# A change to a kernel

A Trainium2 kernel in Tile. Each change is traced through the code before it is run; then its result is given, and at the end why.

## The inputs

From the reference program:

~~~python
D_MODEL = 2048
BATCH = 1
SEQ = 512
DEPTH = 1
DEC_BATCH = 1
DEC_SEQ = 64
PAST_LEN = 128
CHUNK = 64
MIX_W = D_MODEL
ATT_W = MIX_W // 2
SSM_W = MIX_W // 4
POOL_W = MIX_W - ATT_W - SSM_W
N_HEADS = 16
HEAD_DIM = ATT_W // N_HEADS
N_PREV_CHUNKS = 8
PREV_ROWS = N_PREV_CHUNKS * CHUNK
BAND_ROWS = PREV_ROWS + CHUNK
REL_CLIP = 256
SSM_GC = 16
SSM_GROUPS = SSM_W // SSM_GC
SSM_STATE = 64
DT_MIN = 1e-3
DT_MAX = 1e-1
POOL_WINDOWS = (2, 4, 8, 16)
POOL_GROUP_W = POOL_W // len(POOL_WINDOWS)
POOL_HIST = max(POOL_WINDOWS) - 1
IN_COLS = 4 * ATT_W + 2 * SSM_W + 2 * POOL_W
IN_SPLITS = (ATT_W, 2 * ATT_W, 3 * ATT_W, 4 * ATT_W, 4 * ATT_W + SSM_W,
             4 * ATT_W + 2 * SSM_W, 4 * ATT_W + 2 * SSM_W + POOL_W)
EPS = 1e-6
NEG_INF = -1e30
kernel_name = 'hymba_streaming_encoder_step'
~~~

The reference program's inputs, by name, type and shape:

~~~text
x_prompt: float32 [1, 512, 2048]
x_sample: float32 [1, 64, 2048]
c_prompt: float32 [1, 2048]
c_sample: float32 [1, 2048]
cache_k: float32 [1, 1, 128, 16, 64]
cache_v: float32 [1, 1, 128, 16, 64]
state_ssm_re: float32 [1, 1, 32, 64]
state_ssm_im: float32 [1, 1, 32, 64]
state_pool: float32 [1, 1, 15, 512]
norm_g: float32 [1, 2048]
w_ada: float32 [1, 2048, 6144]
b_ada: float32 [1, 6144]
w_in: float32 [1, 2048, 6144]
rel_bias: float32 [1, 16, 513]
ssm_a_re: float32 [1, 32, 64]
ssm_a_im: float32 [1, 32, 64]
ssm_log_dt: float32 [1, 32]
ssm_b_re: float32 [1, 32, 64, 16]
ssm_b_im: float32 [1, 32, 64, 16]
ssm_c_re: float32 [1, 32, 16, 64]
ssm_c_im: float32 [1, 32, 16, 64]
ssm_d: float32 [1, 32, 16]
w_glu: float32 [1, 512, 1024]
b_glu: float32 [1, 1024]
w_pool: float32 [1, 4, 128, 128]
pool_scale: float32 [1, 512]
branch_norm_g: float32 [1, 2048]
w_out: float32 [1, 2048, 2048]
final_norm_g: float32 [2048]
~~~

## The kernel

This version passes the check below. Parts that the changes do not touch are left out, as marked.

~~~python
import math
from contextlib import ExitStack
import concourse.bass as bass
import concourse.tile as tile
from concourse import mybir
from concourse._compat import with_exitstack
from concourse.masks import make_identity
F32 = mybir.dt.float32
F32R = mybir.dt.float32r
I32 = mybir.dt.int32
AF = mybir.ActivationFunctionType
ALU = mybir.AluOpType
PSUM = bass.MemoryType.PSUM
D = 2048
NP = 512
NS = 64
# ... lines 17 to 22 stand in the diff
EXTW = 639
PW = 15 + NP + 15 + NS
WR = 3
# ... lines 26 to 32 stand in the diff
GT = (15, 11)
DISCN = 3
HELD = 3
LASTORD = (4, 0, 1, 2, 3)
LASTENG = ("PE", "DVE", "Activation")
WARM = 12
WLANE = 0
W1POS = 2
# ... lines 41 to 47 stand in the diff
    nc = tc.nc
    V, A, G, PE, SY = nc.vector, nc.scalar, nc.gpsimd, nc.tensor, nc.sync
    const = ctx.enter_context(tc.tile_pool(name="const", bufs=1))
    ckp = ctx.enter_context(tc.tile_pool(name="ckp", bufs=14))
    wp = ctx.enter_context(tc.tile_pool(name="wp", bufs=3))
    def ck(name, dt=F32, shape=(128, 4, NT)):
        return ckp.tile(list(shape), dt, tag="ck", name=name)
    def mul(o, a, b):
        V.tensor_tensor(o, a, b, op=ALU.mult)
    def add(o, a, b):
        V.tensor_tensor(o, a, b, op=ALU.add)
    def sub(o, a, b):
        V.tensor_tensor(o, a, b, op=ALU.subtract)
    def ts(o, a, s1_, s2_, op0, op1):
        V.tensor_scalar(o, a, s1_, s2_, op0=op0, op1=op1)
    def stt(o, a, s, b, op0, op1):
        V.scalar_tensor_tensor(o, in0=a, scalar=s, in1=b, op0=op0, op1=op1)
    ident = const.tile([128, 128], F32, name="ident")
    make_identity(nc, ident)
    onesr = const.tile([128, 128], F32R, name="onesr")
    V.tensor_scalar(onesr, ident, 0.0, 1.0, op0=ALU.mult, op1=ALU.add)
    ones = onesr.bitcast(F32)
    scT = const.tile([128, KT, 2], F32, name="scT")
    cTt = const.tile([128, KT, 2], F32, name="cTt")
    SY.dma_start(cTt, cT)
    A.activation(scT, cTt, AF.Silu)
    pre = const.tile([128, 1], F32, name="pre")
    A.activation(pre, ones[:, 0:1], AF.Sqrt)
    xc = [ck(f"xc{c}") for c in range(4)]
    for n in range(8):
        SY.dma_start(xc[n // 2][:, 2 * (n % 2):2 * (n % 2) + 2], xT[n])
    prm = const.tile([128, 4, KT], F32, name="prm")
    SY.dma_start(prm[:, 0], bsh)
    SY.dma_start(prm[:, 1], bsc)
    SY.dma_start(prm[:, 2], ng)
    SY.dma_start(prm[:, 3], gbr)
    ssqa = const.tile([128, NT], F32, name="ssqa")
    def rms_inv(pool, ssq, n, bias, hbias, shape, tag):
        v = pool.tile(shape, F32, tag=tag + "v", name="v")
        s = pool.tile(shape, F32, tag=tag + "s", name="s")
        ts(v, ssq, -0.5 / n, hbias, ALU.mult, ALU.add)
        if bias is None:
            A.activation(s, v, AF.Sqrt, scale=-2.0)
        else:
            A.activation(s, ssq, AF.Sqrt, scale=1.0 / n, bias=bias)
        r = pool.tile(shape, F32, tag=tag + "r", name="r")
        V.reciprocal(r, s)
        mul(s, r, r)
        mul(s, s, v)
# ... lines 97 to 116 stand in the diff
    def w_split():
        n = wstate[1]
# ... lines 119 to 127 stand in the diff
    def w_next(a):
        n = wstate[2]
        wstate[2] += 1
        while wstate[0] < min(n + 1 + WLOAD, len(wsrc)):
            w_load()
        while wstate[1] < min(n + 1 + WAHEAD, len(wsrc)):
            w_split()
        return [t.rearrange("p (a b) -> p a b", a=a) for t in wsplit.pop(n)]
    hh, hl = [], []
    st = ExitStack()
    sp = st.enter_context(tc.tile_pool(name="sp", bufs=4))
    s1 = st.enter_context(tc.tile_pool(name="s1", bufs=2))
    sc = s1.tile([128, KT, 32], F32, name="sc", bufs=1)
# ... lines 141 to 145 left out
    def load_w1(b):
        if b % 3 == 0:
            w3.append(ck("w3", F32, (128, 3, 768)))
        w = w3[-1][:, b % 3]
        SY.dma_start(w, wf1[b])
        w1t[b] = w
    def load_ada(b):
        for half in range(2):
            if b % 3 == 2:
                a = ck("adac", F32, (128, 8, 256))
# ... lines 156 to 168 left out
    V.tensor_reduce(out=eye4, in_=ident.rearrange("p (g t) -> p t g", g=4), op=ALU.add, axis=mybir.AxisListType.X)
    bg = const.tile([128, 8], F32, name="bg")
# ... lines 171 to 191 left out
        V.tensor_scalar(o, r, cf[0], None, op0=ALU.mult)
# ... lines 193 to 225 left out
        V.tensor_scalar(r0, r0, 0.5, None, op0=ALU.mult)
        mul(r2, r0, r0)
        cf = [(-1.0) ** i / math.factorial(2 * i + 1) for i in range(7, -1, -1)]
        V.tensor_scalar(sh, r2, cf[0], None, op0=ALU.mult)
# ... lines 230 to 236 left out
        V.tensor_scalar(ch_, r2, cf[0], None, op0=ALU.mult)
# ... lines 238 to 241 left out
        V.tensor_scalar(ch_, ch_, 1.0, None, op0=ALU.add)
# ... lines 243 to 283 left out
    first = ExitStack()
    first.enter_context(tc.manual_schedule(engines={getattr(mybir.EngineType, e) for e in ORDERED}))
    pas = {}
    def ada_mm(b, half):
        if half == 0:
            pas[b] = mtile("pa")
        pa = pas[b]
        for k in range(8 * half, 8 * half + 8):
            g = k % 4
            PE.matmul(pa[32 * g:32 * g + 32, 0:256], sc[:, k], adat[b, k // 8][:, k % 8], start=(k < 4),
                      stop=(k >= KT - 4))
    def ada_sel(b):
        pa = pas.pop(b)
        S = s1.tile([128, 256], F32, tag="S", name="S", bufs=1)
        A.copy(S, pa[:, 0:256])
        for z in range(2):
            PE.transpose(pa[:, 256 + 128 * z:384 + 128 * z], S[:, 128 * z:128 * z + 128], ident)
        m4 = s1.tile([128, 4], F32, tag="m4", name="m4", bufs=4)
        V.tensor_reduce(out=m4.rearrange("p (z t) -> p z t", z=2), op=ALU.add, axis=mybir.AxisListType.X,
                        in_=pa[:, 256:512].rearrange("p (z g t) -> p z t g", z=2, g=4)[:, :, 0:2])
# ... lines 304 to 308 left out
    acc = [wp.tile([128, NT], F32, tag="wh", name="acc") for _ in range(2)]
    for n in range(16):
        xv = xc[n // 4][:, n % 4]
        if n < 2:
            A.activation(acc[n], xv, AF.Square)
        else:
            sq = wp.tile([128, NT], F32, tag=("wl", "wr")[n % 2], name="sq")
            if n == 15 and 1:
                mul(sq, xv, xv)
            else:
                A.activation(sq, xv, AF.Square)
            if n < 16:
                add(acc[n % 2], acc[n % 2], sq)
# ... lines 322 to 330 stand in the diff
        for n, a in enumerate(acc):
            PE.matmul(pss[:, t:t + 1], a[:, t0:t0 + 128], ones[:, 0:1], start=n == 0, stop=n == len(acc) - 1)
    ada_mm(0, 0)
    ada_mm(0, 1)
    r = rms_inv(s1, pss[:, 0:5], D, None, -0.5 * EPS, [128, 5], "n")
    wsp = {}
    def split_w(b):
        w = w1t.pop(b)
        wh = wp.tile([128, 768], F32R, tag="wh", name="w1h")
        A.copy(wh, w)
        wl = wp.tile([128, 768], F32R, tag="wl", name="w1l")
# ... lines 342 to 365 stand in the diff
        c, i = divmod(b, 4)
        if i == 0:
            hh.append(ck(f"hh{c}", F32R))
            hl.append(ck(f"hl{c}", F32R))
        xv = xc[c][:, i]
        hs = s1.tile([128, 64], F32, tag="hs", name="hs", bufs=3)
        parts = [(0, slice(0, NP)), (1, slice(NP, NT))]
        for t, tk in parts[::-1] if b == 0 else parts:
            stt(xv[:, tk], xv[:, tk], m4[:, 2 + t:3 + t], rstdx[:, tk], ALU.mult, ALU.mult)
            if t:
                V.tensor_scalar(hs, xv[:, NP:NT], m4[:, 1:2], None, op0=ALU.add)
        for t, tk in parts:
            A.activation(hh[c][:, i, tk], xv[:, tk], AF.Identity, bias=m4[:, t:t + 1])
        for t, tk in ((0, slice(0, NP)), (1, slice(NP, NT))):
            stt(hl[c][:, i, tk], xv[:, tk], m4[:, t:t + 1], hh[c][:, i, tk].bitcast(F32), ALU.add, ALU.subtract)
        w, wh, wl = wsp.pop(b)
        blk[b] = w, wh, wl, hs
    def first_tiles(b, fs):
        w, wh, wl, hs = blk[b]
        c, i = divmod(b, 4)
        f0, l0 = b == 0, b == KT - 1
        for f in fs:
            if f < 6:
                wsl = slice(128 * f, 128 * f + 128)
                PE.matmul(f1p[f], wh[:, wsl], hh[c][:, i, 0:NP], start=f0, stop=False)
                PE.matmul(f1p[f], wl[:, wsl], hh[c][:, i, 0:NP], start=False, stop=False)
                PE.matmul(f1p[f], wh[:, wsl], hl[c][:, i, 0:NP], start=False, stop=l0)
# ... lines 393 to 398 left out
    for b in range(KT):
# ... lines 400 to 407 left out
        if b + 1 < KT:
# ... lines 409 to 411 left out
        if b + 1 < KT:
            ada_sel(b + 1)
            modulate(b + 1)
        if b == KT - 2:
# ... lines 416 to 420 left out
        for _ in range(DISCN if b >= 2 else 0):
# ... lines 422 to 424 left out
    for _ in dg_:
        pass
    SS = ck("SS", F32, (128, 384))
    A.copy(SS[:, 0:192], fS[:, 0:192])
    V.tensor_copy(SS[:, 192:384], fS[:, 192:384])
    fT = mtile("fT")
    i2 = ident.rearrange("p (a f t) -> p f a t", a=2, f=2)
    for f in range(6):
# ... lines 433 to 462 stand in the diff
            for _ in g:
                n += 1
                while done < len(units) and done * total < n * len(units):
                    units[done]()
                    done += 1
        while done < len(units):
            units[done]()
            done += 1
# ... lines 471 to 477 stand in the diff
        SY.dma_start(Tb, bass.AP(tensor=ext.tensor, offset=ext.offset + 2 * j * EXTW,
                                 ap=[[1, 128], [EXTW, 2], [1, 512]]))
        G.memset(Tb[0:64, :, 0:64], -1e30)
        Tbs[j] = Tb
    def kv_load(j):
        kv = ck("kv", F32, (128, 2304))
        kf, vf = kv[:, 0:704], kv[:, 704:704 + NT]
        vt = kv[:, 1280:2048].rearrange("p (b d) -> p b d", b=6)
        SY.dma_start(kf[:, NP:NP + 128], ckT[j])
# ... lines 487 to 513 stand in the diff
    def att_units(j):
        kf, vf, vt = kvs[j]
        Q1, Tb = Q1s[j], Tbs[j]
        K, PT, P = {}, [], {}
        def mid():
            K1 = ap1.tile([128, 2, 704], F32R, tag="K1", name="K1")
            K2 = ap1.tile([128, 2, 704], F32R, tag="K2", name="K2")
            K[0], K[1] = K1, K2
            for h in range(2):
                a, o = halves[h]
                A.copy(K1[a, h], kf[a])
                A.copy(K1[o, h], kf[a])
                sub(K2[a, h], kf[a], K1[a, h].bitcast(F32))
# ... lines 527 to 538 stand in the diff
            nk = 128 * (i + 1) if i < 4 else 192
            if i == 0:
                pt = ck("PT", F32, (128, 2304))
                PT.append((pt[:, 0:2048].rearrange("p (k q) -> p k q", k=4),
                           pt[:, 2048:2304].rearrange("p (k q) -> p k q", k=2)))
            p = ap1.tile([128, 512], F32, tag="P", name="P", bufs=4)
            P[h, i] = p
            s4 = ap1.tile([128, 4], F32, tag="s4", name="s4", bufs=4)
            if i < 4:
                q0 = q_col(h, 128 * i)
                qs, k0 = Q1[:, q0:q0 + 128], 0
                parts = [(slice(0, 128), h, 512 - nk)]
            else:
                qs, k0 = Q1[:, NP:NP + 128], NP
                parts = [(slice(0, 64), 0, 256), (slice(64, 128), 1, 320)]
                G.memset(p[:, 192:256], 0.0)
            ps = mtile("sps", (128, len(parts), nk))
            for n, (_, g, _) in enumerate(parts):
                for z in range(2):
                    PE.matmul(ps[:, n], qs, K[z][:, g, k0:k0 + nk], start=(z == 0), stop=(z == 1))
            for n, (r, g, b0) in enumerate(parts):
                V.tensor_tensor_reduce(out=p[r, 0:nk], in0=ps[r, n], in1=Tb[r, g, ::-1][:, b0:b0 + nk], scale=1.0,
# ... lines 561 to 565 left out
        def ptrans(h, i):
# ... lines 567 to 573 left out
            dst = ptp[:, 0:nb, q0:q0 + 128] if i < 4 else pts
# ... lines 575 to 578 left out
        def av():
# ... lines 580 to 585 left out
            for b in range(2):
                for h in range(2):
                    PE.matmul(avs[64 * h:64 * h + 64], vt[:, 4 + b, 64 * h:64 * h + 64],
                              PT[0][1][:, b, 64 * h:64 * h + 64], start=(b == 0), stop=(b == 1), skip_group_check=True)
            if j % 4 == 0:
                y_att.append(ck(f"yatt{j // 4}"))
            y = y_att[j // 4][:, j % 4]
            A.copy(y[:, 0:NP], av_)
            A.copy(y[:, NP:NT], avs)
            if j == 0:
                A.activation(ssqa, y, AF.Square)
            else:
                sq = ap1.tile([128, NT], F32, tag="sq", name="sq")
# ... lines 599 to 601 left out
        units = [mid, vtr]
        for n in range(len(hi) + 3):
# ... lines 604 to 607 left out
                    ptrans(*hi[n - 3])
            units.append(unit)
        units.insert(-1, lambda: None)
        units.append(av)
        return units
    order = ExitStack()
    if MANUAL:
        order.enter_context(tc.manual_schedule(engines={mybir.EngineType.PE}))
# ... lines 616 to 652 stand in the diff
    def branch_rstd(tiles, ssq, width, out):
        v, s = tiles
        for ch in range(2):
            ps = mtile("bps", (128, HC))
            cs = slice(HC * ch, HC * ch + HC)
            PE.matmul(ps, ones, ssq[:, cs], start=True, stop=True)
            ts(v[:, cs], ps, 1.0 / width, EPS, ALU.mult, ALU.add)
        A.activation(s, v, AF.Ln)
        A.activation(out, s, AF.Exp, scale=-0.5)
        mul(s, out, out)
        stt(s, s, -0.5, v, ALU.mult, ALU.mult)
        stt(out, s, 1.5, out, ALU.add, ALU.mult)
    Mo = s5.tile([128, 4, 4, 32], F32, name="Mo")
    G.memset(Mo, 0.0)
    NCH = NT // 4
    U4 = ck("U4", F32, (128, 4, 4, NCH))
    uv = uT.rearrange("p f (j s) -> p f s j", s=4)
    def u4(q):
        for s in range(4):
            (A.copy if s % 2 else V.tensor_copy)(U4[32 * s:32 * s + 32, q], uv[32 * q:32 * q + 32, :, s])
    gT = ck("gT")
    gview = gT.rearrange("p f (j t) -> p f t j", t=4)
    def s5_units(q):
        qs = slice(4 * q, 4 * q + 4)
        t_ = {}
        def op_x():
            ER = ck("ER", F32, (128, 2304))
# ... lines 680 to 688 left out
            bb = [bc[:, z].unsqueeze(2).to_broadcast([128, 4, 4, 32]) for z in range(2)]
# ... lines 690 to 701 left out
        def op_c():
            tA, tB, bc = t_["tA"], t_["tB"], t_["bc"]
            Ct = s5.tile([128, 2, 4, 5, 32], F32, tag="Ct", name="Ct")
            pb = [p_[:, qs].unsqueeze(3).to_broadcast([128, 4, 5, 32]) for p_ in (pwr, pwi)]
# ... lines 706 to 737 left out
        def op_g(fp):
# ... lines 739 to 747 left out
            a_, b_ = tA[:, fs, 0:NCH], tB[:, fs, 0:NCH]
# ... lines 749 to 762 left out
        def op_h():
# ... lines 764 to 767 left out
            for z in range(2):
                A.copy(hfin[:, z, qs], H[:, z, :, 128])
                A.copy(hfin[:, 2 + z, qs], H[:, z, :, NCH])
                A.copy(H[:, z, :, 128], h0[:, z, qs])
                V.memset(H[:, z, :, 0], 0.0)
            t_["H"] = H
        def op_y():
            Ct, H = t_["Ct"], t_["H"]
            for fp in range(2):
                yp = mtile("yp", (128, 2, NCH))
                for f2 in range(2):
                    f = 2 * fp + f2
                    PE.matmul(yp[:, f2], Mo[:, f].rearrange("p t c -> p (t c)"), U4[:, q, f], start=True, stop=False)
                    for z in range(2):
                        PE.matmul(yp[:, f2], Ct[:, z, f, 1:5].rearrange("p t c -> p (t c)"), H[:, z, f, 0:NCH],
                                  start=False, stop=(z == 1))
                for t in range(4):
                    A.activation(gview[32 * q:32 * q + 32, 2 * fp:2 * fp + 2, t], yp[32 * t:32 * t + 32],
                                 AF.Gelu_apprx_tanh)
            if q == 3:
# ... lines 788 to 799 stand in the diff
        branch_rstd([w[:, 0:NT] for w in ptemp()], ssqa, 1024, ssqa)
# ... lines 801 to 807 stand in the diff
    psc = zp.tile([128, 4], F32, name="psc")
# ... lines 809 to 816 stand in the diff
        G.memset(e[:, 0:15], 0.0)
# ... lines 818 to 826 stand in the diff
        src = e
        step = 1
        for i in range(g + 1):
            dst = w_[i % 2]
            lo = 2 * step - 1
            add(dst[:, lo:PW], src[:, lo:PW], src[:, lo - step:PW - step])
            src = dst
            step *= 2
        return lambda: pool_out(g, wn, e, src, w_[(g + 1) % 2], wpl)
    def pool_out(g, wn, e, src, df, wpl):
        y_pool = ypool[0]
        stt(df[:, 0:NP], src[:, 15:527], 1.0 / wn, e[:, 15:527], ALU.mult, ALU.subtract)
        stt(df[:, NP:NT], src[:, 542:606], 1.0 / wn, e[:, 542:606], ALU.mult, ALU.subtract)
        tw = zp.tile([128, 16], F32, tag="tw", name="tw")
        mul(tw[:, 0:wn - 1], src[:, 15:15 + wn - 1], cinv[:, 0:wn - 1])
        sub(df[:, 0:wn - 1], tw[:, 0:wn - 1], e[:, 15:15 + wn - 1])
        return lambda: lambda: pool_mm(g, df, wpl)
    def pool_mm(g, df, wpl):
        y_pool = ypool[0]
        for chn in range(2):
            po = mtile("po", (128, HC))
            cs = slice(HC * chn, HC * chn + HC)
            PE.matmul(po, wpl, df[:, cs], start=True, stop=True)
            A.activation(y_pool[:, g, cs], po, AF.Copy, scale=psc[:, g:g + 1])
        if g == 0:
            A.activation(ssqp, y_pool[:, g], AF.Square)
        else:
            sq = zp.tile([128, NT], F32, tag="e", name="sq3")
            A.activation(sq, y_pool[:, g], AF.Square)
            add(ssqp, ssqp, sq)
        return (lambda: pool_scale) if g == 3 else None
    def pool_scale():
        y_pool = ypool[0]
# ... lines 860 to 868 stand in the diff
        u = s5_units(q)
        units += u[0:2] + late + u[2:-1]
        late = u[-1:]
    units += [lambda: None] * 2 + late
    def split_g():
        a, b = ck("gh", F32R), ck("gl", F32R)
        gg.extend((a, b))
        for f in range(4):
            A.copy(a[:, f], gT[:, f])
            sub(b[:, f], gT[:, f], a[:, f].bitcast(F32))
    gg = []
    units.append(split_g)
    units[2:2] = [att_scale]
    interleave(gens, units, S5_SPREAD)
    gh, gl = gg
    y_ssm = ck("y_ssm")
    ssqs = s5.tile([128, NT], F32, tag="X", name="ssqs")
    for f in range(4):
        wh, wl = w_next(4)
# ... lines 888 to 895 stand in the diff
            for k in range(4):
                for ws, gs, first, last in ((wh, gh, True, False), (wh, gl, False, False), (wl, gh, False, True)):
                    for chn in range(2):
                        PE.matmul(ps[chn], ws[:, k, 128 * part:128 * part + 128],
                                  gs[:, k, HC * chn:HC * chn + HC], start=(k == 0 and first), stop=(k == 3 and last))
# ... lines 901 to 907 stand in the diff
            sq = s5.tile([128, NT], F32, tag="tB", name="sq2")
            A.activation(sq, y_ssm[:, f], AF.Square)
            add(ssqs, ssqs, sq)
    def ssm_scale():
        rstd = s5.tile([128, NT], F32, tag="XT", name="rstd")
        v = s5.tile([128, NT], F32, tag="tA", name="bv")
        s = s5.tile([128, NT], F32, tag="tB", name="bs")
        branch_rstd([v, s], ssqs, 512, rstd)
        for f in range(4):
            stt(y_ssm[:, f], y_ssm[:, f], prm[:, 3, 8 + f:9 + f], rstd, ALU.mult, ALU.mult)
    yh, yl = {}, {}
    def split_y(c, src):
        a, b = ck(f"yh{c}", F32R), ck(f"yl{c}", F32R)
        yh[c], yl[c] = a, b
# ... lines 922 to 936 stand in the diff
            k = 4 * c + i
            A.copy(ysp[k][:, 0:64], src[:, i, NP:NT])
            sub(ysp[k][:, 64:128], src[:, i, NP:NT], ysp[k][:, 0:64].bitcast(F32))
    for c, src in ((0, y_att[0]), (1, y_att[1]), (3, ypool[0]), (2, y_ssm)):
        split_y(c, src)
        split_sample(c, src)
    xo = []
    for t in range(5):
        n = 128 if t < 4 else 64
        x = ck(f"xo{t}", F32, (128, D))
        SY.dma_start(x[0:n], xp[t * 128:t * 128 + n] if t < 4 else xs)
        xo.append(x)
    ssqf = fin.tile([128, 5, 5], F32, name="ssqf", bufs=1)
    gates, accs, gfs, sums, tms = {}, {}, {}, {}, {}
    def gate_units(n):
        def acc_k(kp):
            if kp == 0:
                bgt = fin.tile([128, 512], F32, tag="gf", name="bgt", bufs=1)
                SY.dma_start(bgt, bass.AP(tensor=bgate.tensor, offset=bgate.offset + 512 * n, ap=[[0, 128], [1, 512]]))
                accs[n] = [fin.tile([128, 512], F32, tag=f"acc{t}", name="acc", bufs=1) for t in range(2)] + [bgt]
            a = fin.tile([128, 2, 512], F32, tag="ada2", name="ada2", bufs=ADA2)
            SY.dma_start(a, wada_g[n, :, 2 * kp:2 * kp + 2])
# ... lines 959 to 973 left out
        def bcast(t):
            if t == 0:
                gates[n] = []
            pg = pf.tile([128, 512], F32, tag="f", name="pg2")
# ... lines 978 to 1001 left out
    def out_group(po, held):
        for kk in range(8 - held):
            wh, wl = w_next(2)
# ... lines 1005 to 1032 left out
        V.tensor_reduce(out=s_[0:m, 0:1], in_=ssqf[0:m, t, 0:3], op=ALU.add, axis=mybir.AxisListType.X)
# ... lines 1034 to 1063 left out
    ws = [w_next(2) for _ in range(HELD)]
# ... lines 1065 to 1067 left out
    with tc.manual_schedule(engines={getattr(mybir.EngineType, e) for e in LASTENG}):
        r = {}
        t0 = None
        A.activation(pre, ssqf[:, 0, 0:1], AF.Sqrt)
        for t in LASTORD[:-1]:
# ... lines 1073 to 1085 left out
            t0 = t
        poB = pf.tile([128, 512], F32, tag="f", name="poB")
        for k, i, wh, wl in steps:
            out_steps((tl,), {tl: po[tl][:, hA]}, False, k == KO[15], wh[:, :, hA], wl[:, :, hA], k, i)
        for k, i, wh, wl in steps:
# ... lines 1091 to 1116 left out
def _layout(i):
    import numpy as np
    def f32(a):
        return np.ascontiguousarray(a)
    o = {}
    o["xp"] = f32(i["x_prompt"][0])
    o["xs"] = f32(i["x_sample"][0])
    o["xT"] = f32(np.concatenate([i["x_prompt"][0], i["x_sample"][0]], axis=0).reshape(576, 8, 2, 128).transpose(1, 3, 2, 0))
    c2 = np.concatenate([i["c_prompt"], i["c_sample"]], axis=0)
    o["cT"] = f32(c2.reshape(2, 16, 128).transpose(2, 1, 0))
    wa = i["w_ada"][0].reshape(16, 128, 3, 16, 128)
    o["wada_ss"] = f32(wa[:, :, 0:2].transpose(3, 1, 0, 2, 4).reshape(16, 128, 16, 256))
    o["wada_g"] = f32(i["w_ada"][0][:, 4096:].reshape(16, 128, 4, 512).transpose(2, 1, 0, 3))
    ba = i["b_ada"][0].reshape(3, 16, 128)
    o["bsh"] = f32(ba[0].T)
    o["bsc"] = f32(ba[1].T)
# ... lines 1133 to 1145 stand in the diff
    o["cv"] = f32(i["cache_v"][0, 0].reshape(128, 8, 128))
    def gs(a):
        r = a.reshape((4, 4, 2) + a.shape[1:])
        return np.moveaxis(r, [2, 3, 1, 0], [0, 1, 2, 3])
    o["sprm"] = f32(np.stack([gs(i["ssm_a_re"][0]).reshape(128, 16), gs(i["ssm_a_im"][0]).reshape(128, 16),
                              gs(np.repeat(i["ssm_log_dt"][0][:, None], 64, axis=1)).reshape(128, 16)], axis=1))
    o["sh0"] = f32(np.stack([gs(i["state_ssm_re"][0, 0]).reshape(128, 16),
                             gs(i["state_ssm_im"][0, 0]).reshape(128, 16)], axis=1))
    for n, k in (("sbr", "ssm_b_re"), ("sbi", "ssm_b_im"), ("scr", "ssm_c_re"), ("sci", "ssm_c_im")):
# ... lines 1155 to 1157 left out
        a = gs(a).reshape(2, 64, 16, 16)
        z = np.zeros((2, 64, 16, 2, 16), a.dtype)
        for g2 in range(2):
            z[g2, :, :, g2] = a[g2]
        o[n] = z.reshape(128, 16, 32)
    o["sd"] = f32(i["ssm_d"][0].reshape(4, 4, 32).transpose(0, 2, 1).reshape(128, 4))
    wg = i["w_glu"][0].reshape(4, 128, 2, 4, 128)
    o["wglu"] = f32(wg.transpose(3, 1, 0, 2, 4).reshape(4, 128, 4, 256))
    o["bglu"] = f32(i["b_glu"][0].reshape(8, 128).T)
    o["spool"] = f32(i["state_pool"][0, 0].reshape(15, 4, 128).transpose(2, 1, 0))
    o["wpool"] = f32(i["w_pool"][0])
    o["pscale"] = f32(i["pool_scale"][0].reshape(4, 128).T)
    o["gbr"] = f32(i["branch_norm_g"][0].reshape(16, 128).T)
    ko = list(range(8)) + list(range(12, 16)) + list(range(8, 12))
# ... lines 1172 to 1178 stand in the diff
         ("v_os", (64, 8, 128)), ("ssm_o", (128, 4, 16)), ("pool_o", (128, 2, 4, 15))]
def _build(nc, arrays):
    args = []
    for name in _INS:
        a = arrays[f"in_{name}_dram"]
        args.append(nc.dram_tensor(f"in_{name}_dram", a.shape, mybir.dt.from_np(a.dtype), kind="ExternalInput").ap())
    for n, (name, shape) in enumerate(_OUTS):
        args.append(nc.dram_tensor(f"out_{n}_dram", shape, F32, kind="ExternalOutput").ap())
    with tile.TileContext(nc) as tc:
        kernel_body(tc, *args)
def _unlayout(y_p, y_s, k_o, v_op, v_os, ssm_o, pool_o):
    import numpy as np
    k = k_o.reshape(16, 64, 576).transpose(2, 0, 1)
    s = ssm_o.reshape(2, 64, 4, 4, 4).transpose(2, 4, 3, 0, 1).reshape(4, 32, 64)
    p = pool_o.transpose(1, 3, 2, 0).reshape(2, 15, 512)
    c = np.ascontiguousarray
    return (c(y_p[None]), c(y_s[None]),
            c(k[None, None, 0:512]), c(v_op.reshape(1, 1, 512, 16, 64)), c(s[None, None, 0]), c(s[None, None, 1]),
            c(p[None, None, 0]),
            c(k[None, None, 512:576]), c(v_os.reshape(1, 1, 64, 16, 64)), c(s[None, None, 2]), c(s[None, None, 3]),
            c(p[None, None, 1]))
def kernel(**inputs):
    import concourse.bacc as bacc
    from concourse.bass_utils import run_bass_kernel_spmd
# ... lines 1203 to 1207 left out
~~~

## The check

Each version is built for the chip and then run in the instruction-level simulator with its race detector on. The run must end, and the outputs must be finite and agree with the reference within bounds. A version can fail by a data race, a semaphore race, a deadlock, NaN or inf, wrong values, a read of memory that it has not written, or a refusal by the build. The simulator fills memory that was never written with NaN and refuses most reads of bytes that still belong to an earlier tile. Tile gives a tile its slot at its first write; tiles of one tag take their slots in the order in which the code first writes them, while other ready work may be reordered; a deadlock over slots is found when the kernel is built.

## Change 1, to the kernel above

~~~diff
--- before.py
+++ after.py
@@ -17,6 +17,8 @@
 NT = NP + NS
 KT = D // 128
 HC = NT // 2
+NA = 448
+NB = NT - NA
 NH = 16
 EPS = 1e-6
 MAGIC = 12582912.0
@@ -26,7 +28,11 @@
 WLOAD = 2
 WAHEAD = 2
 ADA2 = 3
-S5_SPREAD = 231
+S5_SPREAD = 320
+ATT_SPREAD = 478
+GROUPS = ([[8 + j, j, 16 + j] for j in range(2, 8)] + [[32, 33], [34, 35]] +
+          [[24 + 2 * g, 25 + 2 * g, 40 + g] for g in range(4)] + [[44, 45], [46, 47]])
+GROUPS_Z = [[36, 37], [38, 39]]
 PRE = 2
 F1CUT = ((6,), (0,), (1, 2, 3, 4, 5))
 MANUAL = 0
@@ -41,7 +47,7 @@
 SPLIT0 = 1
 ORDERED = ("PE", "SP", "DVE", "Activation")
 @with_exitstack
-def kernel_body(ctx, tc, xp, xs, xT, cT, wada_ss, wada_g, bsh, bsc, bgate, ng, wf1, wrest,
+def kernel_body(ctx, tc, xp, xs, xT, cT, wada_ss, wada_g, bsh, bsc, bgate, ng, wf1, wg3, wg2,
                                    ext, ckT, cv, sprm, sbr, sbi, scr, sci, sh0, sd, wglu, bglu,
                                    spool, wpool, pscale, gbr, wout, gfin,
                                    y_p, y_s, k_o, v_op, v_os, ssm_o, pool_o):
@@ -97,20 +103,32 @@
         stt(r, s, 1.5, r, ALU.add, ALU.mult)
         return r
     psctx = ExitStack()
-    pp = psctx.enter_context(tc.tile_pool(name="pp", bufs=2, space=PSUM))
+    pp = psctx.enter_context(tc.tile_pool(name="pp", bufs=4, space=PSUM))
     pm = psctx.enter_context(tc.tile_pool(name="pm", bufs=4, space=PSUM))
     def mtile(name, shape=(128, 512)):
         return pm.tile(list(shape), F32, tag="m", name=name)
-    wsrc = [wrest[r, :, 8 * h:8 * h + 8] for r in range(38) for h in range(2)]
+    def pjtile(name, shape=(128, 512)):
+        return pp.tile(list(shape), F32, tag="pj", name=name)
+    def group_chunks(groups, g3, g2):
+        out = []
+        for g in groups:
+            if len(g) == 3:
+                out += [wg3[g3, :, 2 * n:2 * n + 2] for n in range(8)]
+                g3 += 1
+            else:
+                out += [wg2[g2, :, 4 * n:4 * n + 4] for n in range(4)]
+                g2 += 1
+        return out
+    wsrc = group_chunks(GROUPS, 0, 0)
     wsrc += [wglu[f] for f in range(4)]
-    wsrc += [wrest[r, :, 8 * h:8 * h + 8] for r in range(38, 42) for h in range(2)]
+    wsrc += group_chunks(GROUPS_Z, 10, 4)
     wsrc += [wout[n, kk] for n in range(4) for kk in range(8)]
     wraw, wsplit = {}, {}
     wstate = [0, 0, 0]
     def w_load():
         n = wstate[0]
-        t = wp.tile([128, 1024], F32, tag="wr", name="w", bufs=WR)
         src = wsrc[n]
+        t = wp.tile([128, 1024], F32, tag="wr", name="w", bufs=WR)[:, 0:src.shape[1] * src.shape[2]]
         SY.dma_start(t.rearrange("p (a b) -> p a b", a=src.shape[1]), src)
         wraw[n] = t
         wstate[0] += 1
@@ -119,9 +137,10 @@
         while wstate[0] <= n:
             w_load()
         t = wraw.pop(n)
-        wh = wp.tile([128, 1024], F32R, tag="wh", name="wh")
+        m = t.shape[1]
+        wh = wp.tile([128, 1024], F32R, tag="wh", name="wh")[:, 0:m]
         A.copy(wh, t)
-        wl = wp.tile([128, 1024], F32R, tag="wl", name="wl")
+        wl = wp.tile([128, 1024], F32R, tag="wl", name="wl")[:, 0:m]
         sub(wl, t, wh.bitcast(F32))
         wsplit[n] = (wh, wl)
         wstate[1] += 1
@@ -322,9 +341,9 @@
             else:
                 acc.append(sq)
     V.tensor_scalar(prm[:, 1], prm[:, 1], 1.0, None, op0=ALU.add)
-    warm = pp.tile([128, 2, 512], F32, tag="pj", name="warm")
+    warm = pjtile("warm")
     for n in range(WARM):
-        PE.matmul(warm[:, 0, 0:128], ident, xc[3][:, WLANE, 0:128], start=True, stop=True)
+        PE.matmul(warm[:, 0:128], ident, xc[3][:, WLANE, 0:128], start=True, stop=True)
     pss = mtile("pss", (128, 8))
     for t in range(5):
         t0 = 128 * t if t < 4 else NT - 128
@@ -342,24 +361,20 @@
         sub(wl, w, wh.bitcast(F32))
         wsp[b] = w, wh, wl
     dg = wp.tile([128, 5, 128], F32, tag="wh", name="dg")
-    rb = pp.tile([128, 2, 512], F32, tag="pj", name="rb")
+    rb = [pjtile("rb") for _ in range(2)]
     rstdx = s1.tile([128, NT], F32, tag="rstdx", name="rstdx", bufs=1)
     for t in range(5):
         V.tensor_scalar(dg[:, t], ident, r[:, t:t + 1], None, op0=ALU.mult)
         if t < 4:
-            PE.matmul(rb[:, 0, 128 * t:128 * t + 128], ones, dg[:, t], start=True, stop=True)
+            PE.matmul(rb[0][:, 128 * t:128 * t + 128], ones, dg[:, t], start=True, stop=True)
         else:
-            PE.matmul(rb[:, 1, 0:64], ones, dg[:, t, 64:128], start=True, stop=True)
+            PE.matmul(rb[1][:, 0:64], ones, dg[:, t, 64:128], start=True, stop=True)
     split_w(0)
     ada_sel(0)
-    A.copy(rstdx[:, NP:NT], rb[:, 1, 0:64])
-    A.copy(rstdx[:, 0:NP], rb[:, 0])
-    fA = pp.tile([128, 2, 512], F32, tag="pj", name="fA")
-    fB = pp.tile([128, 2, 512], F32, tag="pj", name="fB")
-    fC = mtile("fC")
-    fD = mtile("fD")
+    A.copy(rstdx[:, NP:NT], rb[1][:, 0:64])
+    A.copy(rstdx[:, 0:NP], rb[0])
+    f1p = [pjtile("f1") for _ in range(4)] + [mtile("f1m") for _ in range(2)]
     fS = mtile("fS", (128, 384))
-    f1p = [fA[:, 0], fA[:, 1], fB[:, 0], fB[:, 1], fC, fD]
     blk = {}
     def modulate(b):
         m4 = m4s.pop(b)
@@ -433,30 +448,62 @@
         PE.matmul(fT[:, 64 * f:64 * f + 64], SS[:, 128 * (f % 3):128 * (f % 3) + 128], i2[:, f // 3], start=True,
                   stop=True)
     st.close()
-    def f1_pieces(f):
-        return [(f1p[f], 0, NP), (fT[:, 64 * f:64 * f + 64], NP, NS)]
+    def f1_piece(f, z):
+        return [(fT[:, 64 * f:64 * f + 64], NP, NS)] if z else [(f1p[f], 0, NP)]
     pend = []
-    def proj_steps(done):
-        ps = pp.tile([128, 2, 512], F32, tag="pj", name="pj")
-        for k in range(KT):
-            if k % 8 == 0:
-                wh, wl = w_next(8)
-            c, i = divmod(k, 4)
-            for ws, hs, first, last in ((wh, hh, True, False), (wh, hl, False, False), (wl, hh, False, True)):
-                for ch in range(2):
-                    PE.matmul(ps[:, ch, 0:HC], ws[:, k % 8], hs[c][:, i, HC * ch:HC * ch + HC],
-                              start=(k == 0 and first), stop=(k == KT - 1 and last))
-            if k == KT - 1:
-                nxt = done(ps)
-                if callable(nxt):
-                    pend.append(nxt)
-            yield
-            if k in (2, 7, 12) and pend:
-                nxt = pend.pop(0)()
-                if callable(nxt):
-                    pend.append(nxt)
-    def pj_pieces(ps):
-        return [(ps[:, 0, 0:HC], 0, HC), (ps[:, 1, 0:NP - HC], HC, NP - HC), (ps[:, 1, NP - HC:HC], NP, NS)]
+    def run_pend():
+        if pend:
+            nxt = pend.pop(0)()
+            if callable(nxt):
+                pend.append(nxt)
+    def proj_group(done, done_b, bs, head=None):
+        nf = len(done)
+        kc = 2 if nf == 3 else 4
+        n = 0
+        for ch in range(KT // kc):
+            last = ch == KT // kc - 1
+            wh, wl = w_next(kc)
+            if ch == 0:
+                pa = [pjtile("pj") for _ in range(nf)]
+                pb = pjtile("pjb")
+                if head:
+                    head()
+            parts = list(range(nf)) + [nf]
+            if last:
+                parts = parts[-1:] + parts[:-1]
+            for f in parts:
+                for kk in range(kc):
+                    k = kc * ch + kk
+                    c, i = divmod(k, 4)
+                    f0, l0 = k == 0, k == KT - 1
+                    if f < nf:
+                        wsl = slice(128 * f, 128 * f + 128)
+                        PE.matmul(pa[f][:, 0:NA], wh[:, kk, wsl], hh[c][:, i, 0:NA], start=f0, stop=False)
+                        PE.matmul(pa[f][:, 0:NA], wh[:, kk, wsl], hl[c][:, i, 0:NA], start=False, stop=False)
+                        PE.matmul(pa[f][:, 0:NA], wl[:, kk, wsl], hh[c][:, i, 0:NA], start=False, stop=l0)
+                    else:
+                        o = pb[:, 0:128 * nf]
+                        PE.matmul(o, hh[c][:, i, NA:NT], wh[:, kk], start=f0, stop=False)
+                        PE.matmul(o, hh[c][:, i, NA:NT], wl[:, kk], start=False, stop=False)
+                        PE.matmul(o, hl[c][:, i, NA:NT], wh[:, kk], start=False, stop=l0)
+                    if l0 and f == nf:
+                        b_ = bs()
+                        nt = b_.shape[1] // 128
+                        with tc.high_priority():
+                            A.copy(b_, pb[:, 0:128 * nt])
+                    if l0 and f < nf:
+                        nxt = done[f](pa[f][:, 0:NA])
+                        if callable(nxt):
+                            pend.append(nxt)
+                    if l0 and f == nf - 2:
+                        bt = mtile("bt", (128, nt, 128))
+                        for g in range(nt):
+                            PE.transpose(bt[:, g], b_[:, 128 * g:128 * g + 128], ident)
+                        done_b(bt, pb)
+                    yield
+                    n += 1
+                    if n % 7 == 3:
+                        run_pend()
     def interleave(gens, units, total):
         n, done = 0, 0
         for g in gens:
@@ -471,7 +518,7 @@
     at = ExitStack()
     ap1 = at.enter_context(tc.tile_pool(name="ap1", bufs=1, reuse_waits="tile"))
     y_att = []
-    kvs, Q1s, Tbs = {}, {}, {}
+    kvs, kvt, Q1s, Tbs = {}, {}, {}, {}
     halves = [(slice(0, 64), slice(64, 128)), (slice(64, 128), slice(0, 64))]
     def att_load(j):
         Tb = ap1.tile([128, 2, 512], F32, tag="Tb", name="Tb", bufs=2)
@@ -487,27 +534,38 @@
         SY.dma_start(vt[:, 4], cv[:, j])
         G.memset(vt[64:128, 5], 0.0)
         kvs[j] = (kf, vf, vt)
+        kvt[j] = kv
     def q_col(h, t0):
         return t0 if h == 0 else t0 + 640 if t0 < NP else t0 + 64
     def evac_q(j, pieces):
-        Q1 = ap1.tile([128, 2 * NT], F32R, tag="Q1", name="Q1", bufs=2)
-        Q1s[j] = Q1
+        if j not in Q1s:
+            Q1s[j] = ap1.tile([128, 2 * NT], F32R, tag="Q1", name="Q1", bufs=2)
+        Q1 = Q1s[j]
         for ps, t0, n in pieces:
             for h in range(2):
                 a, o = halves[h]
                 c0 = q_col(h, t0)
-                A.activation(Q1[a, c0:c0 + n], ps[a], AF.Copy, scale=0.125)
-                stt(Q1[o, c0:c0 + n], ps[a], 0.125, Q1[a, c0:c0 + n].bitcast(F32), ALU.mult, ALU.subtract)
+                if h == 0 or t0 + n <= NP or t0 >= NP:
+                    dst = Q1[:, c0:c0 + n]
+                else:
+                    dst = Q1[:, 576:1152].rearrange("p (a b) -> p a b", b=64)[:, 0:9:8]
+                    ps = ps.rearrange("p (a b) -> p a b", a=2)[:, ::-1]
+                A.activation(dst[a], ps[a], AF.Copy, scale=0.125)
+                stt(dst[o], ps[a], 0.125, dst[a].bitcast(F32), ALU.mult, ALU.subtract)
     def evac_k(j, pieces):
         kf = kvs[j][0]
         for ps, t0, n in pieces:
-            o = t0 if t0 < NP else 640
-            A.copy(kf[:, o:o + n], ps)
+            if t0 < NP < t0 + n:
+                A.copy(kvt[j][:, t0:t0 + 384].rearrange("p (a b) -> p a b", a=2)[:, :, 0:64],
+                       ps.rearrange("p (a b) -> p a b", a=2))
+            else:
+                o = t0 if t0 < NP else 640
+                A.copy(kf[:, o:o + n], ps)
+    def store_k(j):
+        kf = kvs[j][0]
         SY.dma_start(k_o[j, :, 0:NP], kf[:, 0:NP])
         SY.dma_start(k_o[j, :, NP:NT], kf[:, 640:704])
     def evac_v(j, pieces):
-        if j not in kvs:
-            kv_load(j)
         vf = kvs[j][1]
         for ps, t0, n in pieces:
             V.tensor_copy(vf[:, t0:t0 + n], ps)
@@ -527,12 +585,19 @@
                 sub(K2[o, h], kf[a], K1[a, h].bitcast(F32))
         def vtr():
             pv = mtile("pv", (128, 4, 128))
-            for i in range(4):
-                PE.transpose(pv[:, i], vf[:, 128 * i:128 * i + 128], ident)
-            pw = mtile("pw", (128, 128))
-            PE.transpose(pw[0:64], vf[:, NP:NT], ident)
-            A.copy(vt[:, 0:4], pv)
-            A.copy(vt[0:64, 5], pw[0:64])
+            if j < 2:
+                for i in range(4):
+                    PE.transpose(pv[:, i], vf[:, 128 * i:128 * i + 128], ident)
+                pw = mtile("pw", (128, 128))
+                PE.transpose(pw[0:64], vf[:, NP:NT], ident)
+                A.copy(vt[:, 0:4], pv)
+                A.copy(vt[0:64, 5], pw[0:64])
+            else:
+                for i in range(4):
+                    n = min(128, NA - 128 * i)
+                    PE.transpose(pv[0:n, i], vf[:, 128 * i:128 * i + n], ident)
+                A.copy(vt[:, 0:3], pv[:, 0:3])
+                A.copy(vt[0:64, 3], pv[0:64, 3])
             SY.dma_start(v_op[:, j].rearrange("(b p) d -> p b d", p=128), vt[:, 0:4])
             SY.dma_start(v_os[:, j], vt[0:64, 5])
         def softmax(h, i):
@@ -616,37 +681,49 @@
     for j in range(2):
         att_load(j)
         kv_load(j)
-    kv_load(2)
     first.close()
-    evac_v(0, f1_pieces(2))
-    evac_k(0, f1_pieces(1))
-    evac_q(0, f1_pieces(0))
-    evac_q(1, f1_pieces(3))
-    evac_k(1, f1_pieces(4))
-    evac_v(2, f1_pieces(5))
-    def proj_v(j):
-        yield from proj_steps(lambda ps: evac_v(j, pj_pieces(ps)))
-    def proj_kq(j):
-        att_load(j)
-        for e in (evac_k, evac_q):
-            yield from proj_steps(lambda ps, e=e: e(j, pj_pieces(ps)))
-    def proj_u(f):
-        yield from proj_steps(lambda ps: evac_u(f, ps))
+    for z in range(2):
+        evac_k(0, f1_piece(0, z))
+        evac_v(0, f1_piece(1, z))
+        evac_q(0, f1_piece(2, z))
+        evac_k(1, f1_piece(3, z))
+        evac_v(1, f1_piece(5, z))
+        evac_q(1, f1_piece(4, z))
+    store_k(0)
+    store_k(1)
+    def group_kqv(j):
+        def b(bt, pb):
+            vt = kvs[j][2]
+            V.tensor_copy(vt[64:128, 3], pb[0:64, 256:384])
+            V.tensor_copy(vt[0:64, 5], pb[64:128, 256:384])
+            evac_k(j, [(bt[:, 0], NA, NB)])
+            store_k(j)
+            evac_q(j, [(bt[:, 1], NA, NB)])
+        return proj_group([lambda ps, e=e: e(j, [(ps, 0, NA)]) for e in (evac_k, evac_q, evac_v)], b,
+                          lambda: kvt[j][:, 2048:2304], lambda: kv_load(j))
     uTs = []
-    def evac_u(f, ps):
-        if f == 0:
-            uTs.append(ck("uT"))
-        A.copy(uTs[0][:, f].rearrange("p (c t) -> p c t", c=2), ps[:, :, 0:HC])
-    interleave([proj_v(1), proj_kq(2), proj_v(3)], att_units(0) + att_units(1), 64)
-    for j in range(2, 7):
-        units = att_units(j)
-        interleave([proj_kq(j + 1), proj_v(j + 2) if j < 6 else proj_u(0)], units, 48)
-    interleave([proj_u(f) for f in range(1, 4)], att_units(7), 48)
+    def group_u(f0):
+        def a(f, ps):
+            if f == 0:
+                uTs.append(ck("uT"))
+            A.copy(uTs[0][:, f, 0:NA], ps)
+        return proj_group([lambda ps, f=f0 + i: a(f, ps) for i in range(2)],
+                          lambda bt, pb: A.copy(uTs[0][:, f0:f0 + 2, NA:NT], bt), lambda: kvt[7][:, 2048:2304])
+    aus = {}
+    def att_unit(j, n):
+        if n == 0:
+            if 1 <= j < NH // 2 - 1:
+                att_load(j + 1)
+            aus[j] = att_units(j)
+            assert len(aus[j]) == 16
+        aus[j][n]()
+    interleave([group_kqv(j) for j in range(2, 8)] + [group_u(0), group_u(2)],
+               [lambda j=j, n=n: att_unit(j, n) for j in range(8) for n in range(16)], ATT_SPREAD)
     uT = uTs[0]
     at.close()
     zs = ExitStack()
     yp_ = ctx.enter_context(tc.tile_pool(name="ysp", bufs=1))
-    ysp0 = yp_.tile([128, 8, 128], F32R, name="ysp0")
+    ysp0 = yp_.tile([128, 4, 128], F32R, name="ysp0")
     zp = zs.enter_context(tc.tile_pool(name="zp", bufs=1, reuse_waits="tile"))
     ss = ExitStack()
     s5 = ss.enter_context(tc.tile_pool(name="s5", bufs=1, reuse_waits="tile"))
@@ -788,12 +865,15 @@
                 SY.dma_start(ssm_o, hfin)
         return [op_x, op_c, op_xt, lambda: op_e(0), lambda: op_e(1), lambda: op_e(2), op_k, lambda: op_g(0),
                 lambda: op_g(1), op_s, op_h, op_y]
-    def gate_z(y, ps):
-        z = zp.tile([128, 2, HC], F32, tag="z", name="z")
+    def z_a(y, ps):
+        z = zp.tile([128, NA], F32, tag="z", name="z")
         with tc.high_priority():
-            A.activation(z, ps[:, :, 0:HC], AF.Silu)
-        yv = y.rearrange("p (c t) -> p c t", c=2)
-        mul(yv, yv, z)
+            A.activation(z, ps, AF.Silu)
+        mul(y[:, 0:NA], y[:, 0:NA], z)
+    def z_b(y, bt, bS):
+        z = bS[:, 0:2 * NB].rearrange("p (f t) -> p f t", f=2)
+        A.activation(z, bt[:, 0:2], AF.Silu)
+        mul(y[:, :, NA:NT], y[:, :, NA:NT], z)
     def ptemp():
         return [zp.tile([128, PW], F32, tag=f"w{z}", name=f"w{z}") for z in range(2)]
     def att_scale():
@@ -801,7 +881,7 @@
     def gate_att(f, ps):
         y = y_att[f // 4][:, f % 4]
         stt(y, y, prm[:, 3, f:f + 1], ssqa, ALU.mult, ALU.mult)
-        gate_z(y, ps)
+        z_a(y, ps)
     cinv = zp.tile([128, 16], F32, name="cinv")
     for t in range(16):
         G.memset(cinv[:, t:t + 1], 1.0 / (t + 1))
@@ -809,8 +889,8 @@
     SY.dma_start(psc, pscale)
     ssqp = zp.tile([128, NT], F32, name="ssqp")
     ypool = []
-    def pool_branch(g, ps):
-        wn = 2 << g
+    es = {}
+    def pool_b(g, bt):
         if g == 0:
             ypool.append(ck("y_pool"))
         e = zp.tile([128, PW], F32, tag="e", name="e")
@@ -818,9 +898,13 @@
         SY.dma_start(e[:, 527:542], spool[:, g])
         wpl = zp.tile([128, 128], F32, tag="wpl", name="wpl")
         SY.dma_start(wpl, wpool[g])
-        for pv_, t0, n in pj_pieces(ps):
-            o = 15 + t0 if t0 < NP else 542
-            A.copy(e[:, o:o + n], pv_)
+        A.copy(e[:, 15 + NA:15 + NP], bt[:, 0:NP - NA])
+        A.copy(e[:, 542:606], bt[:, NP - NA:NB])
+        es[g] = e, wpl
+    def pool_a(g, ps):
+        wn = 2 << g
+        e, wpl = es.pop(g)
+        A.copy(e[:, 15:15 + NA], ps)
         SY.dma_start(pool_o[:, 0, g], e[:, 512:527])
         SY.dma_start(pool_o[:, 1, g], e[:, 591:606])
         w_ = ptemp()
@@ -860,9 +944,26 @@
         branch_rstd([w[:, 0:NT] for w in ptemp()], ssqp, 512, ssqp)
         for f in range(4):
             stt(y_pool[:, f], y_pool[:, f], prm[:, 3, 12 + f:13 + f], ssqp, ALU.mult, ALU.mult)
-    gens = [proj_steps(lambda ps, f=f: gate_att(f, ps)) for f in range(8)]
-    gens += [proj_steps(lambda ps, g=g: pool_branch(g, ps)) for g in range(4)]
-    gens += [proj_steps(lambda ps, f=f: gate_z(ypool[0][:, f], ps)) for f in range(4)]
+    def group_b(bb):
+        t = []
+        def bs(n):
+            t.append(zp.tile([128, 384], F32, tag="bS", name="bS")[:, 0:n])
+            return t[0]
+        return bs, lambda bt, pb: bb(bt, t[0])
+    def group_zp(g):
+        y = y_att[g // 2][:, 2 * (g % 2):2 * (g % 2) + 2]
+        def b(bt, bS):
+            z_b(y, bt, bS)
+            pool_b(g, bt[:, 2])
+        bs, db = group_b(b)
+        return proj_group([lambda ps: gate_att(2 * g, ps), lambda ps: gate_att(2 * g + 1, ps),
+                           lambda ps: pool_a(g, ps)], db, lambda: bs(384))
+    def group_z(y, f0):
+        def a(f, ps):
+            z_a(y()[:, f], ps)
+        bs, db = group_b(lambda bt, bS: z_b(y()[:, f0:f0 + 2], bt, bS))
+        return proj_group([lambda ps, f=f0 + i: a(f, ps) for i in range(2)], db, lambda: bs(256))
+    gens = [group_zp(g) for g in range(4)] + [group_z(lambda: ypool[0], f) for f in (0, 2)]
     units = [lambda: (u4(0), u4(1)), lambda: (u4(2), u4(3))]
     late = []
     for q in range(4):
@@ -888,8 +989,7 @@
         ps2 = {}
         for part in (1, 0):
             if part == 0:
-                pg_ = pp.tile([128, 2, 512], F32, tag="pj", name="pg")
-                ps = [pg_[:, chn, 0:HC] for chn in range(2)]
+                ps = [pjtile("pg", (128, HC)) for chn in range(2)]
             else:
                 ps = [mtile("pgb", (128, HC)) for chn in range(2)]
             ps2[part] = ps
@@ -901,7 +1001,8 @@
         sg = s5.tile([128, 2, HC], F32, tag="tA", name="sg")
         for chn in range(2):
             A.activation(sg[:, chn], ps2[1][chn], AF.Sigmoid, bias=bg[:, 4 + f:5 + f])
-        stt(y_ssm[:, f].rearrange("p (c t) -> p c t", c=2), pg_[:, :, 0:HC], bg[:, f:f + 1], sg, ALU.add, ALU.mult)
+        for chn in range(2):
+            stt(y_ssm[:, f, HC * chn:HC * chn + HC], ps2[0][chn], bg[:, f:f + 1], sg[:, chn], ALU.add, ALU.mult)
         if f == 0:
             A.activation(ssqs, y_ssm[:, f], AF.Square)
         else:
@@ -922,15 +1023,15 @@
         for i in range(4):
             A.copy(a[:, i], src[:, i])
             sub(b[:, i], src[:, i], a[:, i].bitcast(F32))
-    interleave([proj_steps(lambda ps, f=f: gate_z(y_ssm[:, f], ps)) for f in range(4)], [ssm_scale], 4)
+    interleave([group_z(lambda: y_ssm, f) for f in (0, 2)], [ssm_scale], 4)
     ss.close()
     zs.close()
     psctx.close()
     order.close()
     pf = ctx.enter_context(tc.tile_pool(name="pf", bufs=8, space=PSUM, reuse_waits="tile"))
     fin = ctx.enter_context(tc.tile_pool(name="fin", bufs=2, reuse_waits="tile"))
-    ysp1 = fin.tile([128, 8, 128], F32R, name="ysp1", bufs=1)
-    ysp = [(ysp0, ysp1)[k // 8][:, k % 8] for k in range(KT)]
+    ysp1 = fin.tile([128, 12, 128], F32R, name="ysp1", bufs=1)
+    ysp = [ysp0[:, k] if k < 4 else ysp1[:, k - 4] for k in range(KT)]
     KO = list(range(8)) + list(range(12, 16)) + list(range(8, 12))
     def split_sample(c, src):
         for i in range(4):
@@ -1133,13 +1234,11 @@
     o["bgate"] = f32(i["b_ada"][0][4096:].reshape(1, 2048))
     o["ng"] = f32(i["norm_g"][0].reshape(16, 128).T)
     wi = i["w_in"][0].reshape(16, 128, 48, 128)
-    order = [0, 8, 16, 1, 9, 18]
-    rest = [17]
-    for j in range(2, 8):
-        rest += [8 + j, j] + [17 + j] * (j < 7)
-    rest += list(range(32, 36)) + list(range(24, 32)) + list(range(40, 44)) + list(range(44, 48)) + list(range(36, 40))
+    order = [8, 16, 0, 9, 1, 17]
     o["wf1"] = f32(wi[:, :, order].reshape(16, 128, 768))
-    o["wrest"] = f32(wi[:, :, rest].transpose(2, 1, 0, 3))
+    for n in (3, 2):
+        cols = [g for g in GROUPS + GROUPS_Z if len(g) == n]
+        o[f"wg{n}"] = f32(wi[:, :, cols].transpose(2, 1, 0, 3, 4).reshape(len(cols), 128, 16, 128 * n))
     rb = i["rel_bias"][0]
     o["ext"] = f32(np.concatenate([rb[:, 129:513], np.repeat(rb[:, 512:513], 255, axis=1)], axis=1))
     o["ckT"] = f32(i["cache_k"][0, 0].reshape(128, 8, 128).transpose(1, 2, 0))
@@ -1172,7 +1271,7 @@
     o["wout"] = f32(i["w_out"][0].reshape(16, 128, 4, 512)[ko].reshape(8, 2, 128, 4, 512).transpose(3, 0, 2, 1, 4))
     o["gfin"] = f32(i["final_norm_g"].reshape(1, 2048))
     return o
-_INS = ["xp", "xs", "xT", "cT", "wada_ss", "wada_g", "bsh", "bsc", "bgate", "ng", "wf1", "wrest", "ext", "ckT", "cv",
+_INS = ["xp", "xs", "xT", "cT", "wada_ss", "wada_g", "bsh", "bsc", "bgate", "ng", "wf1", "wg3", "wg2", "ext", "ckT", "cv",
         "sprm", "sbr", "sbi", "scr", "sci", "sh0", "sd", "wglu", "bglu", "spool", "wpool", "pscale", "gbr",
         "wout", "gfin"]
 _OUTS = [("y_p", (512, 2048)), ("y_s", (64, 2048)), ("k_o", (8, 128, 576)), ("v_op", (512, 8, 128)),
~~~

### Trace

1. Diff in order.
   - Constants: NA=448, NB=128, S5_SPREAD 320, ATT_SPREAD 478, GROUPS lists.
   - Inputs: `wrest` becomes `wg3`, `wg2`.
   - PSUM: `pp` goes to 4 one-bank slots of tag "pj"; `pm` keeps 4.
   - Weight stream: variable width in tags wr/wh/wl.
   - Startup: `warm`, `rb`, `f1p` become one-bank tiles.
   - `proj_steps` becomes `proj_group` with banks `pa`, `pb`, `bt`.
   - Attention: `kvt`, strided `evac_q`/`evac_k`, split `vtr`, one long interleave; `kv_load(j)` becomes the group's head.
   - Gates and pool: `z_a`/`z_b`, `pool_b`/`pool_a`, tag "bS".
   - GLU: two "pg" banks.
   - Tail: `ysp0` has 4 blocks, `ysp1` 12. Host: layouts and `_INS`.

2. Do the weights arrive in the order used? GROUPS holds 6+4=10 triples and 2+2=4 pairs, so `group_chunks(GROUPS_Z, 10, 4)` starts at the right rows. A triple chunk is 2x384=768 columns, a pair chunk 4x256=1024. `w_next(kc)` gets kc=2 or 4 to match; wglu stays 4x256 and wout 2x512. The order [8,16,0,9,1,17] gives k0,v0,q0,k1,q1,v1, and the evacuations use pieces 0,1,2,3,4,5 accordingly. Correct.

3. PSUM. 4+4 slots fill the 8 banks. At startup warm, rb0, rb1, f1_0 take four "pj" slots; f1_1..3 reuse warm and the two rb banks, whose readers `A.copy(rstdx...)` come before. A triple group takes 3+1 banks, first written in order pa0, pa1, pa2, pb. Each accumulation has its own bank and starts once, at k==0. The Trainium skill's PSUM page says a `first_mm` clears a whole bank over the written quadrants; no two open accumulations share one. `bt` holds transposes only.

4. Does the token-major part land correctly? `pb` rows 0..63 are tokens 448..511, rows 64..127 the sample. `vt[64:128,3]` and `vt[0:64,5]` receive them; `vtr` fills vt[:,0:3] and rows 0:64 of block 3, with n=128,128,128,64. K: `kvt[j][:,448:832]` as 2x192 cut to 64 gives columns 448..511 and 640..703. Q for h=1: blocks 0 and 8 of columns 576..1151 are 576..639 (sample) and 1088..1151 (tokens 448..511); the source is reversed to match. Every read byte has a writer.

5. Scratch `kvt[j][:,2048:2304]`: kf ends at 704, vf at 1280, vt at 2048, so it is free. `bs()` gives width 256, nt=2. For the u groups `uTs` is created in done[0], before `done_b` at f==nf-2=0.

6. Q1 and Tb with 2 slots. A kqv group yields 8x4x2=64 steps; a u group 4x3x4=48; total 480. Units number 8x16=128, so a unit is issued while done*478 < n*128. At group 2's `evac_q`, about n=60, 17 units are out, so attention 0 has ended. At group 7, n=380, 102 are out and 96 are needed. Attention 7 starts at n=419, after group 7 ends at 384. These hold.

7. Tag "ck" has 14 slots, and `kv_load(j)` has moved to the start of a group. Held throughout attention: hh 4, hl 4. Each attention makes two PT tiles, since `if i == 0` allocates one per head and 4x512 columns are one head's keys by queries. Which tiles are alive when `kv_load(7)` is issued? Group 7 starts after n=320: 85*478=40630 < 40960, so 86 units are out, the last being attention 5's units 0..5. Attention 4's `av` (unit 79) has created y_att[1]. Alive: hh/hl 8, y_att 2, kv5, kv6 = 12, plus PT tiles of attention 5.

8. When are those PT tiles first written? The units are mid, vtr, then n=0,1,...; `ptrans(*hi[n - 3])` first runs in unit 5. Only hi[0] has been transposed by then, so at most one PT is written. The second head's PT is written at unit 6 at the earliest, for any order of hi. The order of hi and the copy lines are left out; the delay of three is printed. So the code order in tag "ck" is: PT5a, kv7, PT5b.

9. Slots: 12 + PT5a = 13, kv7 = 14, and PT5b needs a fifteenth. Can anything alive be released first? kv5 and PT5a wait for `av` of attention 5, whose matmuls read `PT` of both heads. kv6 and kv7 wait for attentions 6 and 7, whose PT tiles come behind PT5b in the same tag. hh and hl are read by group 7, the u groups and the z groups later. y_att is read by the gates. None can go without PT5b.

10. Does the old schedule resolve the count? There kv7 was loaded in `evac_v(7)` at the last of 48 steps, with 47 counted: done*48 < 47*16 gives all 16 units, so attention 5's `av` was already issued. Its peak of kv5, kv6, two PT, two y_att and 8 is exactly 14. The new early head adds one tile.

11. An earlier trip: at group 6 (n=256, 69 units) kv4, kv5, kv6, y_att0, 8 and two PT make 14. y_att[1] comes next, but its first write follows the `av` matmuls that free the PT tiles, so it obtains a slot. Only group 7 closes the cycle.

12. Later code: pool_scale is the fifth `run_pend` (n=3,10,17,24,31), before the z gate at about 43. `gate_att` for both columns precedes `z_b`. In GLU each half reads its own bank. `ysp` indices cover 16. Space: z −512, bS +1536, ysp0 −2048 bytes, and ysp1 +2048 in `fin`. No fault there.

13. Weighing: values and PSUM use hold up. The slot cycle kv7 → PT5b → av(5) follows from printed counts, with the hidden order of hi not affecting it; a hidden earlier write to PT would be the one escape. The forecast is a slot deadlock found at the build.

Verdict before the run: it deadlocks (chance of passing: 17 in 100).

### Result

The version deadlocked.

~~~text
DeadlockException: Deadlock detected!
Tile PT_3811 (needed by I-3917, InstTensorCopy from kernel.py::641) is waiting for a slot of tag 'ck' of pool 'ckp' (bufs=14); all of that tag's slots are held by PT_3655, hh0_268, hh1_527, hh2_825, hh3_1135, hl0_269, hl1_528, hl2_826, hl3_1136, kv_2860, kv_3315, kv_3774, yatt0_1870, yatt1_3582.
Tile av_3999 (needed by I-4000, InstMatmult from kernel.py::648) is waiting for a slot of tag 'm' of pool 'pm' (bufs=4); all of that tag's slots are held by tp_3915, tp_3927, tp_3943, tp_3978.
Tile wh_4627 (needed by I-4628, InstTensorCopy from kernel.py::142) is waiting for a slot of tag 'wh' (without tag= or offset=, a tile's tag is its name) of pool 'wp' (bufs=3); all of that tag's slots are held by wh_4384, wh_4461, wh_4541.
Tile pj_4546 (needed by I-4570, InstMatmult from kernel.py::481) is waiting for a slot of tag 'pj' (without tag= or offset=, a tile's tag is its name) of pool 'pp' (bufs=4); all of that tag's slots are held by pj_4233, pj_4234, pj_4545, pjb_4235.
Tile w_4886 (needed by I-4887, InstDMACopy from kernel.py::132) is waiting for a slot of tag 'wr' of pool 'wp' (bufs=3); all of that tag's slots are held by w_4625, w_4726, w_4777.
If the tiles on a line above must be live at the same time, raise bufs= for their tag or give some of them another tag.
  line 1304, in kernel: _build(nc, arrays)
  line 1286, in _build: with tile.TileContext(nc) as tc:
~~~

## Trying a fix

Steps 7 to 9 found this. The first line of the message is their cycle: `PT_3811` waits on 'ck' (bufs=14), held by the first PT (`PT_3655`), eight hh/hl, two yatt and three kv, `kv_3774` being `kv_load(7)`. The load belongs in the group's last chunk, before its first use.

~~~diff
--- before.py
+++ after.py
@@ -467,6 +467,6 @@
                 pa = [pjtile("pj") for _ in range(nf)]
                 pb = pjtile("pjb")
-                if head:
-                    head()
+            if last and head:
+                head()
             parts = list(range(nf)) + [nf]
             if last:
~~~

Group 7's last chunk starts after n=376, when 101 units are out, attention 5's `av` (unit 95) among them. Then hh/hl 8, y_att 2, kv6 and kv7 make 12, and attention 6's two PT tiles 14. Group 6 loads after 84 units, reaching 14 likewise. Each load still precedes `bs()` and the evacuations; no space is added. The main risk is a later slot fault in the gate phase, whose instructions the build had not yet ordered. Chance of passing: 77 in 100.

The patched version passed the check.

The run confirms that the build ends and the outputs agree once the load waits for the last chunk; the patched version was not run on a chip. It cures the fault and keeps the rest of the change. It gives up issuing `kv_load(j)` ahead of each kqv group's first seven chunks in the code order. All six loads move with one line, so no other place needs mending. The counts 376, 101 and 84 hold.

## Why change 1 failed

The deciding rule, stated with the check, is that slots of one tag are taken in the code order of first writes. A `kv` load coded ahead of the second PT therefore goes first, even when only that PT lets older tiles go. Before the change `evac_v(7)` made the load in its group's last step, when all 16 units of attention 5 were already issued.

On a chip. The build stops while the instructions are being ordered, so no program exists and nothing reaches a chip.

The trace in hindsight. The forecast before the run was right: a slot deadlock found at the build. Steps 7 to 9 decided it. The recounts of 17, 102 and n=419 in step 6, of the 14-tile peak in step 10 and of 69 units in step 11 hold. Step 8 worked without the `hi` order and the copy lines, which are left out. The doubt kept in step 13, "a hidden earlier write to PT", is settled by the message: a PT tile still needed a slot at its InstTensorCopy while the newest `kv` held one.

To carry over. When a change moves a tile's first write earlier in an interleaved schedule, count at that point the live tiles of its tag and those the current unit sequence must still write before it can release any.
